# A change to a kernel

A Trainium2 kernel in raw Bass. Each change is traced through the code before it is run; then its result is given, and at the end why.

## The inputs

From the reference program:

~~~python
D_MODEL = 1024
BATCH = 1
SEQ = 512
DEPTH = 1
D_MIX = D_MODEL
ATTN_WIDTH = D_MIX // 2
HEAD_DIM = 64
N_HEADS = ATTN_WIDTH // HEAD_DIM
CONV_WIDTH = D_MIX - ATTN_WIDTH
CONV_GROUPS = CONV_WIDTH // HEAD_DIM
CONV_K = 31
D_IN = 3 * ATTN_WIDTH + N_HEADS + 2 * CONV_WIDTH
D_FF = int(math.ceil((8 * D_MODEL / 3) / 256) * 256)
Q_BLOCK = 128
N_MOD = 6
EPS = 1e-6
DEPTH_2 = 2
N_A_LAYERS = DEPTH_2 // 2
N_B_LAYERS = DEPTH_2 - N_A_LAYERS
M_EXPAND = 2
M_D_INNER = M_EXPAND * D_MODEL
M_HEADDIM = 64
M_HEADS = M_D_INNER // M_HEADDIM
M_GROUPS = 4
M_D_STATE = 128
M_D_CONV = 4
M_CHUNK = 128
M_CONV_DIM = M_D_INNER + 2 * M_GROUPS * M_D_STATE
M_IN_DIM = 2 * M_D_INNER + 2 * M_GROUPS * M_D_STATE + M_HEADS
SB_HEAD_DIM = 64
SB_HEADS = D_MODEL // SB_HEAD_DIM
SB_WIDTH = SB_HEADS * SB_HEAD_DIM
SB_BLOCK = 128
_drawn_inputs = setup_inputs
def setup_inputs(seed=0):
    out = dict(first_inputs(seed))
    for name, value in second_inputs(seed + 1).items():
        if name != "x":
            out[name + "_2"] = value
    return out
def setup_inputs(seed=0):
    import zlib
    import numpy as np
    out = dict(_drawn_inputs(seed))
    spreads = {}
    factors = {'conv_b': 8.0,
     'conv_ln_g': 3.706,
     'conv_ln_b': 8.0,
     'mix_pre_g': 2.847,
     'mix_post_g': 3.576,
     'ffn_pre_g': 2.721,
     'ffn_post_g': 4.053,
     'ada_b': 3.491,
     'ada_b_2': 4.789,
     'norm_g_2': 2.669,
     'm_conv_b_2': 8.0,
     'm_d_2': 11.914,
     'm_norm_g_2': 4.145,
     'kv_ada_b_2': 8.0,
     'kv_norm_g_2': 8.0}
    for name, (base, spread) in spreads.items():
        noise = np.random.default_rng([zlib.crc32(name.encode()), seed]).standard_normal(out[name].shape)
        drawn = base * np.exp(spread * noise) if base else spread * noise
        out[name] = __import__('jax').numpy.asarray(drawn.astype(out[name].dtype))
    for name, factor in factors.items():
        out[name] = (out[name] * factor).astype(out[name].dtype)
    return out
~~~

## The kernel

This version passes the check below. Parts that the changes do not touch are left out, as marked.

~~~python
from contextlib import ExitStack
import numpy as np
import concourse.bass as bass
from concourse import mybir
F32 = mybir.dt.float32
F32R = mybir.dt.float32r
ALU = mybir.AluOpType
ACT = mybir.ActivationFunctionType
AX = mybir.AxisListType
P = 128
S = 512
TB = S // P
D = 1024
KT = D // P
EPS = 1e-6
NEG = -1.0e30
AW = D // 2
HD = 64
H1 = AW // HD
CT = AW // P
CK = 31
DFF = 2816
FT = DFF // P
MI = 2 * D
MT = MI // P
MH = MI // HD
MG = 4
MN = 128
XT = (MI + 2 * MG * MN) // P
MK = 4
H2 = D // HD
SEGS = [("conv", CT), ("q1", AW // 256), ("k1", AW // 256), ("v1", AW // 256), ("wo", KT // 2),
        ("ffn_in", FT), ("ffn_out", FT // 2), ("xbc", XT // 2), ("z", MT // 2), ("m_out", MT // 2),
        ("k2", KT // 2), ("v2", KT // 2), ("q2", KT // 2), ("z2", KT // 2), ("sb_out", KT // 2)]
FIRST = {}
NPAN = 0
for _name, _n in SEGS:
    FIRST[_name] = NPAN
    NPAN += _n
COUNT = dict(SEGS)
MOD = dict(sh1=0, sc1=8, g1=16, sh2=24, sc2=32, g2=40, msh=48, msc=56, mg=64, kvsh=72, kvsc=80, ssh=88,
           ssc=96, sg=104)
NMOD = 112
NADA = NMOD // 2
ADA_C2 = 24
ADA_FIRST = 10
ADA_OWN = 8
VEC = {}
NVEC = 0
for _name, _n in [("c", KT), ("c2", KT), ("ada_b", NMOD), ("mix_pre", KT), ("mix_post", KT), ("ffn_pre", KT),
                  ("ffn_post", KT), ("conv_w", CT * CK), ("conv_b", CT), ("ln_g", CT), ("ln_b", CT),
                  ("norm2", 2 * KT), ("mconv_w", XT * MK), ("mconv_b", XT), ("m_norm", MT), ("m_d", MT),
                  ("kv_norm", KT), ("final", KT), ("b_f", 1), ("dt_bias", 1), ("a_log", 1)]:
    VEC[_name] = (NVEC, _n)
    NVEC += _n
CST = dict(ident=0, upper=1, neg_after=2, neg_from=3, ones=4)
def at(c, i):
    return c + 2 * i
def pairs(e, n, body):
    if n // 2 >= 2:
        with e.Fori(0, n // 2) as i:
            for u in range(2):
                body(i, u)
    else:
        for i in range(n // 2):
            for u in range(2):
                body(i, u)
    if n % 2:
        body(n // 2, 0)
def build(nc, x_in, panels, ada, vecs, cst, w_f, w_dt, x_kept, ac_rows, out):
    ctx = ExitStack()
    with ctx:
        def sem(name):
            return ctx.enter_context(nc.semaphore(name))
        def sbuf(scope, name, shape, dt=F32):
            return scope.enter_context(nc.sbuf_tensor(name, shape, dt))
# ... lines 77 to 81 left out
        hhi = sbuf(ctx, "hhi", [P, KT, S], F32R)
        hlo = sbuf(ctx, "hlo", [P, KT, S], F32R)
# ... lines 84 to 86 left out
        ada_raw = sbuf(ctx, "ada_raw", [P, 2, KT, 256])
# ... lines 88 to 91 left out
        cs = sbuf(ctx, "cs", [P, 2, KT])
# ... lines 93 to 95 left out
        ps = ctx.enter_context(nc.psum_tensor("ps", [P, 8, S], F32))
        MODB = 4
        ident = consts[:, CST["ident"], :]
        ones = consts[:, CST["ones"], :]
        ident_r = exact[:, CST["ident"], :]
        def v(name, i=None, n=None):
            a, w = VEC[name]
            if i is None:
                return vec[:, a:a + w]
            return vec[:, a + i:a + i + (n or 1)]
# ... lines 106 to 110 left out
        panels_used = sem("panels_used")
        pair_free = [sem("pair_free0"), sem("pair_free1")]
        ada_landed = [sem("ada_landed0"), sem("ada_landed1")]
# ... lines 114 to 116 left out
        acc_ready = sem("acc_ready")
        mod_done = sem("mod_done")
# ... lines 119 to 125 left out
        def load_panel(e, c, i):
            if c + (0 if isinstance(i, int) else 0) >= 2 or not isinstance(i, int):
                e.wait_ge(lo_split, at(c - 1, i))
            e.dma_start(raw[:, c % 2, :, :].rearrange("p t n -> p (t n)"),
                        panels[at(c, i)]).then_inc(w_landed[c % 2], 16)
        def load_ada(e, c, i):
            if c >= ADA_OWN + 2:
                e.wait_ge(acc_ready, at(c - 1, i))
            e.dma_start(ada_raw[:, c % 2, :, :].rearrange("p k n -> p (k n)"),
                        ada[at(c, i)]).then_inc(ada_landed[c % 2], 16)
        def split_hi(e, c, i):
            e.wait_ge(w_landed[c % 2], (c // 2 + i + 1) * 16)
            if c >= 2 or not isinstance(i, int):
                e.wait_ge(panels_used, at(c - 1, i))
            e.activation(whi[:, c % 2, :, :], raw[:, c % 2, :, :], ACT.Copy).then_inc(hi_split, 1)
        def split_lo(e, c, i):
            e.wait_ge(hi_split, at(c + 1, i))
            e.tensor_tensor(wlo[:, c % 2, :, :], raw[:, c % 2, :, :], whi[:, c % 2, :, :].bitcast(F32),
                            ALU.subtract).then_inc(lo_split, 1)
        def ada_reduce(e, c, i, sums=None):
            e.wait_ge(ada_landed[c % 2], (c // 2 + i + 1 - ADA_OWN // 2) * 16)
            which = 0 if c < ADA_C2 else 1
            e.tensor_tensor(ada_raw[:, c % 2, :, :], ada_raw[:, c % 2, :, :],
                            cs[:, which, :].unsqueeze(2).to_broadcast([P, KT, 256]),
                            ALU.mult).then_inc(ada_mul, 1)
            for width, before, done in ((4, ada_mul, ada_add), (2, ada_add, ada_add2), (1, ada_add2, acc_ready)):
                e.wait_ge(before, at(c + 1 - ADA_FIRST, i))
                if width == 1 and sums is None:
                    e.wait_ge(mod_done, at(c - 1, i))
                part = ada_raw[:, c % 2, 0:width, :]
                e.tensor_tensor((ada_acc[:, c % 2, :] if sums is None else sums).unsqueeze(1) if width == 1 else part, part,
                                ada_raw[:, c % 2, width:2 * width, :], ALU.add).then_inc(done, 1)
        def ada_columns(e, c, i):
            e.wait_ge(acc_ready, at(c + 1, i))
            for b in range(2):
                col = c * 2 + i * 4 + b
# ... lines 162 to 167 stand in the diff
            e.tensor_tensor(mod[:, lo:hi], ps[:, bank, lo:hi], v("ada_b")[:, lo:hi], ALU.add).then_inc(mod_read, 1)
        PASSES = ((whi, 0), (whi, 1), (wlo, 0))
        def in_panel(e, c, qc, i, src, by_token):
            e.wait_ge(lo_split, at(c + 1, i))
            e.wait_ge(pair_free[qc % 2], qc // 2 + 1 + i)
            for b in range(TB if by_token else 2):
                for k in range(KT):
                    for n, (w, part) in enumerate(PASSES):
                        flags = dict(start=(k == 0 and n == 0), stop=(k == KT - 1 and n == 2))
                        if by_token:
                            o = ps[:, 2 * (qc % 2) + b // 2, (b % 2) * 256:(b % 2) * 256 + 256]
                            mm = e.matmul(o, src[part][:, k, b * P:(b + 1) * P],
                                          w[:, c % 2, 2 * k:2 * k + 2, :], **flags)
                        else:
                            mm = e.matmul(ps[:, 2 * (qc % 2) + b, :], w[:, c % 2, 2 * k + b, :],
                                          src[part][:, k, :], **flags)
            mm.then_inc(panels_used, 1)
        def out_projection(e, name, parts, ready=None):
            c0, n = FIRST[name], COUNT[name]
            per = n // len(parts)
            def panel(c, i, src, k0, first, last):
                e.wait_ge(lo_split, at(c + 1, i))
# ... lines 190 to 197 left out
                mm.then_inc(panels_used, 1)
            for s, src in enumerate(parts):
                lo = 1 if s == 0 else 0
                hi = per - 1 if s == len(parts) - 1 else per
# ... lines 202 to 218 left out
        def stream(e, name, *, load=False, hi=False, lo=False, keep_last=0):
            c0, n = FIRST[name], COUNT[name]
            def step(i, u):
                if load:
                    load_panel(e, c0 + u + 4, i)
                if hi:
                    split_hi(e, c0 + u + 2, i)
                if lo:
                    split_lo(e, c0 + u + 2, i)
            ahead = 4 if load else 2
            whole = min(n, NPAN - ahead - c0)
            if whole == n:
                pairs(e, n - keep_last, step)
            else:
                for k in range(whole):
                    step(k // 2, k % 2)
        def out_block(name, parts):
            with nc.Block() as block:
                @block.sync
                def _(sp):
                    stream(sp, name, load=True, keep_last=1)
                @block.scalar
                def _(act):
                    act.activation(warm[:], ones[:, 0:1], ACT.Sqrt)
                    stream(act, name, hi=True, keep_last=1)
                @block.vector
                def _(dve):
                    stream(dve, name, lo=True, keep_last=1)
                @block.tensor
                def _(pe):
                    out_projection(pe, name, parts)
# ... lines 250 to 252 left out
        warm = sbuf(ctx, "warm", [P, 1])
        ORDER = [7, 6, 0, 1, 2, 3, 4, 5]
        def boundary(post, gate, targets, final=False, mods=None, room=None, panel=None, count=1, split=True,
# ... lines 256 to 263 left out
            with ExitStack() as tmp:
# ... lines 265 to 274 left out
                with nc.Block() as block:
                    if split and panel:
                        @block.sync
                        def _(sp):
                            load_panel(sp, panel[0] + 3, 0)
# ... lines 280 to 301 left out
                    def _(pe):
                        for s in norms:
# ... lines 304 to 310 left out
                            for j in range(KT):
                                pe.wait_ge(*n_("sq_ready", (KT if s and normed else 0) + j + 1))
                                pe.matmul(ps[:, bank, :], ones, sq[:, j % 3, :], start=j == 0,
                                          stop=j == KT - 1).then_inc(N["ss_used"], 1)
                            if late and s == 0:
                                a0, a1, sums = late
                                pe.wait_ge(*n_("std_ready", 1))
                                pe.wait_ge(acc_ready, a1)
# ... lines 319 to 325 stand in the diff
                            c, qc = panel
                            pe.wait_ge(pair_free[qc % 2], qc // 2 + 1)
                            pe.wait_ge(lo_split, c + 1)
# ... lines 329 to 339 left out
                            mm.then_inc(panels_used, 1)
                            for r in range(1, count):
                                in_panel(pe, c + r, qc + r, 0, (thi, tlo), False)
                    @block.vector
                    def _(dve):
                        if mods:
                            read_mod(dve, *mods)
                            dve.wait_ge(mod_read, read_counts[mods])
                        if normed:
                            dve.tensor_tensor(coef[:, 0, :], v(post), m(gate), ALU.mult).then_inc(N["coef_ready"], 1)
                        def target_coefs():
                            for t, (gain, sc, sh, thi, tlo) in enumerate(targets):
                                dve.scalar_tensor_tensor(out=coef[:, 1 + t, :], in0=m(sc), scalar=1.0, in1=gain,
                                                         op0=ALU.add, op1=ALU.mult).then_inc(N["coef_ready"], 1)
# ... lines 354 to 396 left out
                        for t, (gain, sc, sh, thi, tlo) in enumerate(targets):
                            if not t:
                                dve.wait_ge(*n_("coef_ready", normed + nt))
                            def lo(k):
                                n = t * KT + k
                                dve.wait_ge(*n_("hi_ready", n + 1))
                                dve.scalar_tensor_tensor(out=tlo[:, k, :], in0=h0[:, k % 2, :],
                                                         scalar=m(sh)[:, k:k + 1], in1=thi[:, k, :].bitcast(F32),
                                                         op0=ALU.add, op1=ALU.subtract).then_inc(N["lo_ready"], 1)
# ... lines 406 to 415 left out
                    if normed:
                        @block.gpsimd
                        def _(pool):
                            for j in range(0, KT, 2):
                                k = ORDER[j]
                                pool.wait_ge(*n_("scaled", j + 1))
                                pool.tensor_tensor(x[:, k, :], x[:, k, :], y[:, k, :],
                                                   ALU.add).then_inc(N["x_new0"], 1)
                    if final:
                        @block.sync
                        def _(sp):
                            for k in range(KT):
                                sp.wait_ge(*n_("out_ready", k + 1))
                                sp.dma_start(out[k], y[:, k, :]).then_inc(N["out_stored"], 16)
                            sp.wait_ge(N["out_stored"], 16 * KT)
            for name, n in (("y_kept", normed), ("sq_ready", KT * len(norms)), ("ss_used", KT * len(norms)),
                            ("std_ready", len(norms)), ("rs_ready", len(norms)), ("scaled", KT * normed), ("x_new0", KT // 2 * fresh),
# ... lines 433 to 439 stand in the diff
            dve.wait_ge(ws_ready, base + 2)
            dve.tensor_copy(whi_s[:, :, 0:n], raw_s[:, :, 0:n]).then_inc(ws_ready, 1)
            dve.wait_ge(ws_ready, base + 3)
            dve.tensor_tensor(wlo_s[:, :, 0:n], raw_s[:, :, 0:n], whi_s[:, :, 0:n].bitcast(F32),
                              ALU.subtract).then_inc(ws_ready, 1)
        def small_projection(pe, whi_s, wlo_s, ready):
            pe.wait_ge(ws_ready, ready)
            for k in range(KT):
                for n, (w, part) in enumerate(((whi_s, hhi), (whi_s, hlo), (wlo_s, hhi))):
# ... lines 449 to 483 left out
        with ExitStack() as seg:
# ... lines 485 to 519 left out
                def _(act):
                    act.wait_ge(setup, 32)
                    act.activation(cs[:].rearrange("p a b -> p (a b)"), vec[:, 0:2 * KT],
                                   ACT.Silu).then_inc(ada_chain, 1)
                    act.activation(exact[:], consts[:, 0:4, :], ACT.Copy)
                    act.wait_ge(x_landed, 16)
                    for k in range(KT):
                        if k >= 3:
                            act.wait_ge(xss, k - 2)
                        act.activation(xsq[:, k % 3, :], x[:, k, :], ACT.Square).then_inc(xsq_ready, 1)
                    act.wait_ge(xss, KT)
                    act.wait_ge(pair_free[0], 1)
                    act.activation(rs0[:], ps[:, 0, :], ACT.Sqrt, bias=eps[:, 0:1], scale=1.0 / D).then_inc(x_std, 1)
                    split_hi(act, 0, 0)
                    split_hi(act, 1, 0)
                @block.gpsimd
                def _(pool):
                    pool.wait_ge(ada_chain, 1)
                    for c in range(ADA_FIRST):
                        if BY[c] == "P":
                            pool.wait_ge(*landed(c))
                            pool.tensor_tensor(landing(c), landing(c),
                                               cs[:, 0, :].unsqueeze(2).to_broadcast([P, KT, 256]),
                                               ALU.mult).then_inc(first_mul, 1)
# ... lines 544 to 599 left out
            boundary("none", None, [(v("mix_pre"), "sc1", "sh1", hhi, hlo)], mods=(0, ADA_FIRST),
                     panel=(0, 0), split=False, given=rs0[:])
        with ExitStack() as kept:
            macc = sbuf(kept, "macc", [P, 8, 256])
            with ExitStack() as seg:
# ... lines 605 to 615 left out
                sel = sbuf(seg, "sel", [P, H1], F32R)
# ... lines 617 to 622 left out
                ncum = lsq[0:H1, 2, :]
# ... lines 624 to 628 left out
                A = {k: sem("a1_" + k) for k in ("tap", "sel", "lf", "nc_hi", "nc", "qkhi", "hfree",
# ... lines 630 to 633 left out
                a0, w0 = ADA_FIRST, FIRST["wo"]
                DENSE = 7
                scale = HD ** -0.5
                units = [divmod(n, TB) for n in range(NU)]
                PLACE = {4: 4, 5: 6, 6: 8, 7: 5, 8: 7, 9: 9}
# ... lines 639 to 646 stand in the diff
                    j = min(at_hand, key=lambda j: ((j, left[j] - 1) in TAPS[-1:], left[j]))
                    TAPS.append((j, left[j]))
                    left[j] += 1
                TAP_NO = {jt: n for n, jt in enumerate(TAPS)}
                def conv_taps(dve, n0, n1):
                    for n in range(n0, min(n1, len(TAPS))):
                        j, tap = TAPS[n]
                        w = v("conv_w", j * CK + tap)
                        src = u[:, j, tap:tap + S]
                        if tap == 0:
                            dve.tensor_scalar(cv[:, j, :], src, w, v("conv_b", j), ALU.mult,
                                              ALU.add).then_inc(A["tap"], 1)
                        else:
                            dve.wait_ge(A["tap"], TAP_NO[j, tap - 1] + 1)
                            dve.scalar_tensor_tensor(out=cv[:, j, :], in0=src, scalar=w, in1=cv[:, j, :],
                                                     op0=ALU.mult, op1=ALU.add).then_inc(A["tap"], 1)
                with nc.Block() as block:
# ... lines 664 to 673 stand in the diff
                                sp.dma_start(raw[:, j % 2, :, :].rearrange("p t n -> p (t n)"),
# ... lines 675 to 683 stand in the diff
                    def _(pe):
                        for c in range(1, DENSE):
# ... lines 686 to 693 stand in the diff
                            nw = max(nk, 2 * P)
                            if n == 0:
                                pe.wait_ge(pair_free[0], 4)
                                pe.wait_ge(pair_free[1], 4)
                                pe.wait_ge(A["nc"], 2)
                                pe.wait_ge(A["sel"], 3)
# ... lines 700 to 743 left out
                        def project(m):
                            H, r = divmod(m, KT)
                            name, c, b = HALVES[H]
                            if r == 0:
# ... lines 748 to 751 left out
                                else:
                                    pe.wait_ge(pair_free[0], 5)
# ... lines 754 to 765 left out
                            if r == KT - 1:
                                mm.then_inc(A["half"], 1)
                                if b == 1:
                                    pe.sem_inc(panels_used, 1)
# ... lines 770 to 776 left out
                        def mean():
                            pe.wait_ge(A["tap"], len(TAPS))
                            pe.wait_ge(mod_read, read_counts[(10, 12)])
                            for j in range(CT):
                                mm = pe.matmul(ps[:, 4, :], ones, cv[:, j, :], start=j == 0, stop=j == CT - 1)
                            mm.then_inc(A["mean"], 1)
                        def variance():
                            pe.wait_ge(A["centred"], CT)
                            for j in range(CT):
                                pe.wait_ge(A["sq"], j + 1)
                                mm = pe.matmul(ps[:, 4, :], ones, lsq[:, j, :], start=j == 0, stop=j == CT - 1)
# ... lines 788 to 793 stand in the diff
                                for _ in range(half):
                                    project(m)
                                    m += 1
# ... lines 797 to 838 left out
                    def _(act):
                        for s in range(DENSE):
                            pair = s % 2
# ... lines 842 to 912 left out
                        act.activation(lrs[:], ps[:, 4, :], ACT.Sqrt, bias=eps[:, 0:1], scale=1.0 / AW).then_inc(A["std"], 1)
                        split_hi(act, w0 + 2, 0)
                        act.wait_ge(panels_used, 10)
                        for j in range(CT):
                            act.wait_ge(A["scaled"], j + 1)
                            act.activation(lsq[:, j, :], cv[:, j, :], ACT.Silu, bias=v("ln_b", j)).then_inc(A["silu"], 1)
                            act.wait_ge(A["silu"], j + 1)
                            act.activation(hhi[:, CT + j, :], lsq[:, j, :], ACT.Copy).then_inc(A["chi"], 1)
                        act.activation(warm[:], ones[:, 0:1], ACT.Sqrt)
                        for r in range(3, 5):
                            split_hi(act, w0 + r, 0)
                    @block.vector
# ... lines 925 to 935 stand in the diff
                        for s in range(DENSE):
                            pair = s % 2
                            bank = ps[:, 2 * pair:2 * pair + 2, :]
                            if s < 4:
                                dve.wait_ge(sg_ready, s + 1)
                                ins = dve.tensor_tensor(u[:, s, CK - 1:], ps[:, 2 * pair, :], sg[:, pair, :], ALU.mult)
                                ins.then_inc(pair_free[pair], 1)
                                dve.wait_ge(pair_free[pair], s // 2 + 2)
                                if s == 0:
                                    dve.wait_ge(pad_ready, 1)
                            elif s == 4:
                                dve.wait_ge(A["qkhi"], 1)
                                dve.scalar_tensor_tensor(out=qlo[:, 0:2, :], in0=bank, scalar=scale,
                                                         in1=qhi[:, 0:2, :].bitcast(F32), op0=ALU.mult,
                                                         op1=ALU.subtract).then_inc(pair_free[pair], 1)
                            elif s == 5:
                                dve.wait_ge(A["qkhi"], 2)
                                dve.tensor_tensor(klo[:, 0:2, :], bank, khi[:, 0:2, :].bitcast(F32),
                                                  ALU.subtract).then_inc(pair_free[pair], 1)
# ... lines 955 to 957 left out
                            if s == 4:
# ... lines 959 to 968 left out
                                dve.tensor_tensor_scan(ncum, ones[0:H1, 0:1].to_broadcast([H1, S]), nlf, 0.0,
                                                       ALU.mult, ALU.add).then_inc(A["lf"], 1)
# ... lines 971 to 994 left out
                        for n in range(NU + 4):
# ... lines 996 to 1011 left out
                            if n == NU:
                                dve.wait_ge(A["mean"], 1)
                                for j in range(CT):
                                    dve.scalar_tensor_tensor(out=cv[:, j, :], in0=ps[:, 4, :], scalar=-1.0 / AW,
                                                             in1=cv[:, j, :], op0=ALU.mult,
                                                             op1=ALU.add).then_inc(A["centred"], 1)
                        assert done_taps >= len(TAPS)
# ... lines 1019 to 1024 left out
                        split_lo(dve, w0 + 2, 0)
                        for j in range(CT):
                            dve.wait_ge(A["chi"], j + 1)
                            dve.tensor_tensor(hlo[:, CT + j, :], lsq[:, j, :], hhi[:, CT + j, :].bitcast(F32),
                                              ALU.subtract).then_inc(A["clo"], 1)
                        for r in range(3, 5):
                            split_lo(dve, w0 + r, 0)
# ... lines 1032 to 1088 stand in the diff
            assert MH * TB == P
            dtq = sbuf(seg, "dtq", [P, P])
            acq = sbuf(seg, "acq", [P, P])
            state = sbuf(seg, "state", [P, MG, MI // MG])
            dt_seq = sem("dt_seq")
            rows_stored = sem("rows_stored")
# ... lines 1095 to 1101 stand in the diff
                wd_lo = sbuf(tmp, "wd_lo", [P, KT, P], F32R)
                dtt = sbuf(tmp, "dtt", [P, 4, P])
                one_row = sbuf(tmp, "one_row2", [P, P])
                aneg = sbuf(tmp, "aneg", [P, 2])
                tap0 = sem("tap0")
                taps = sem("taps")
                xs_ready = sem("xs_ready")
                with nc.Block() as block:
                    @block.sync
# ... lines 1111 to 1127 stand in the diff
                        def step(i, r):
                            pair = (q0 + r) % 2
                            act.wait_ge(panels_used, at(c0 + r + 1, i))
                            for b in range(2):
# ... lines 1132 to 1134 left out
                                act.activation(xbc[:, bass.ds(t, 1), :], ps[:, 2 * pair + b, :], ACT.Identity,
                                               bias=vec[:, bass.ds(bc, 1)],
                                               scale=vec[:, bass.ds(wc, 1)]).then_inc(tap0, 1)
                            split_hi(act, c0 + r + 2, i)
                            act.wait_ge(taps, 6 * r + 6 + i * 12)
                            for half in (1, 0):
                                both = xbc[:, bass.ds(2 * r + i * 4, 2), half * 256:half * 256 + 256]
                                act.activation(both, both, ACT.Silu).then_inc(xs_ready, 1)
                        pairs(act, 4, step)
# ... lines 1144 to 1146 left out
                    def _(dve):
# ... lines 1148 to 1150 left out
                        def step(i, r):
                            pair = (q0 + r) % 2
                            for s in range(1, MK):
                                for b in range(2):
# ... lines 1155 to 1160 left out
                                    ins = dve.scalar_tensor_tensor(
                                        out=xbc[:, bass.ds(t, 1), s:S], in0=ps[:, 2 * pair + b, 0:S - s],
                                        scalar=vec[:, bass.ds(wc, 1)], in1=xbc[:, bass.ds(t, 1), s:S],
                                        op0=ALU.mult, op1=ALU.add)
                                    ins.then_inc(taps, 1)
                            dve.wait_ge(taps, 6 * r + 6 + i * 12)
                            dve.sem_inc(pair_free[pair], 1)
                            split_lo(dve, c0 + r + 2, i)
                        pairs(dve, 4, step)
# ... lines 1170 to 1172 left out
                        dve.tensor_tensor(dtq[:], dtt[:, 2, :], dtt[:, 1, :], ALU.add).then_inc(dt_seq, 1)
                        dve.tensor_scalar(aneg[:, 1:2], aneg[:, 0:1], -1.0, None, ALU.mult).then_inc(dt_seq, 1)
                        dve.wait_ge(dt_seq, 4)
                        dve.tensor_scalar(dtt[:, 3, :], dtq[:], aneg[:, 1:2], None, ALU.mult).then_inc(dt_seq, 1)
                        dve.wait_ge(dt_seq, 5)
# ... lines 1178 to 1194 stand in the diff
            NN = TB * NB
            c0, q0, cm = FIRST["z"], 44, FIRST["m_out"]
            IN_LAYING = [4, 4, 4, 0]
# ... lines 1198 to 1220 left out
            def lo_part(dve, g):
                for t in range(4 * g, 4 * g + 4):
                    hi, lo = hi_lo(t)
                    dve.wait_ge(G["hi"], t + 1)
                    dve.tensor_tensor(lo, xbc[:, t, :], hi.bitcast(F32), ALU.subtract).then_inc(G["lo"], 1)
# ... lines 1226 to 1229 left out
            with ExitStack() as tmp:
# ... lines 1231 to 1251 left out
                with nc.Block() as block:
# ... lines 1253 to 1271 left out
                    def _(pe):
# ... lines 1273 to 1361 left out
                        def m_panel(k):
# ... lines 1363 to 1368 left out
                            for j in range(4):
                                parts = hi_lo(4 * g + j)
# ... lines 1371 to 1384 left out
                    def _(act):
# ... lines 1386 to 1389 left out
                        def take_z(p):
                            pair = (q0 + p) % 2
# ... lines 1392 to 1457 left out
                    def _(pool):
                        for n in range(NN):
                            c, b = n // NB, n % NB
                            pool.wait_ge(M["dec"], n + 1)
                            pool.wait_ge(M["cbm"], c + 1)
                            pool.tensor_tensor(dec[:, n % 2, :, :], dec[:, n % 2, :, :],
                                               cb[:, b // 2, :].unsqueeze(1).to_broadcast([P, HB, P]),
                                               ALU.mult).then_inc(M["mat"], 1)
# ... lines 1466 to 1556 left out
        with ExitStack() as seg:
# ... lines 1558 to 1569 left out
            c0, q0 = FIRST["k2"], 52
# ... lines 1571 to 1590 left out
            with nc.Block() as block:
                @block.sync
                def _(sp):
                    for r in range(2):
                        load_ada(sp, NADA - 2 + r, 0)
                    for j in range(4, 6):
                        sp.wait_ge(lo_split, c0 + j - 1)
                        sp.dma_start(raw[:, (c0 + j) % 2, :, :].rearrange("p t n -> p (t n)"),
                                     panels[place(j)]).then_inc(w_landed[(c0 + j) % 2], 16)
                    sp.dma_start(x_kept, x[:]).then_inc(x_stored, 16)
                    for j in range(6, 20):
                        sp.wait_ge(lo_split, c0 + j - 1)
                        sp.dma_start(raw[:, (c0 + j) % 2, :, :].rearrange("p t n -> p (t n)"),
                                     panels[place(j)]).then_inc(w_landed[(c0 + j) % 2], 16)
                    sp.wait_ge(B["t_done"], NU)
                    sp.wait_ge(B["olo"], KT)
                    sp.dma_start(x[:], x_kept).then_inc(x_back, 16)
                @block.gpsimd
                def _(pool):
                    for r in range(2):
                        ada_reduce(pool, NADA - 2 + r, 0)
                    for n in range(NU):
                        nk = (n % TB + 1) * P
                        pool.wait_ge(B["rest"], n + 1)
                        pool.tensor_tensor(sig[:, n % 3, :, 0:nk], sig[:, n % 3, :, 0:nk],
                                           rest[:, n % 2, :, S - nk + 1:S + 1], ALU.mult).then_inc(B["am"], 1)
                @block.tensor
                def _(pe):
# ... lines 1619 to 1667 left out
                    def project(n, kt):
                        mh, r = divmod(n, STEPS)
                        name, i, b, c = half_of(mh)
                        if r == 0 and kt == 0:
                            if b == 0:
                                pe.wait_ge(lo_split, c + 1)
                            if mh >= 2:
                                before, ib, _, _ = half_of(mh - 2)
# ... lines 1676 to 1749 left out
                def _(act):
                    for j in range(9):
                        pair = (q0 + j) % 2
# ... lines 1753 to 1809 left out
                def _(dve):
                    dve.memset(zero[:], 0.0).then_inc(B["zero"], 1)
                    dve.memset(rest[:, :, :, S:S + 1], 1.0).then_inc(B["zero"], 1)
                    for j in range(9):
                        pair = (q0 + j) % 2
# ... lines 1815 to 1892 left out
def kernel(**inputs):
# ... lines 1894 to 1916 left out
    vectors = dict(
# ... lines 1918 to 1921 left out
        norm2=_tiles(g["norm_g_2"]),
# ... lines 1923 to 1949 left out
~~~

## The check

Each version is built for the chip and then run in the instruction-level simulator with its race detector on. The run must end, and the outputs must be finite and agree with the reference within bounds. A version can fail by a data race, a semaphore race, a deadlock, NaN or inf, wrong values, a read of memory that it has not written, or a refusal by the build. The simulator fills memory that was never written with NaN and refuses most reads of bytes that still belong to an earlier tile.

## Change 1, to the kernel above

~~~diff
--- before.py
+++ after.py
@@ -162,6 +162,15 @@
                 mm = e.matmul(ps[:, MODB, col:col + 1] if isinstance(i, int) else ps[:, MODB, bass.ds(col, 1)],
                               ada_acc[:, c % 2, b * P:(b + 1) * P], ones[:, 0:1], start=True, stop=True)
             mm.then_inc(mod_done, 1)
+        def ada_direct(e, c):
+            e.wait_ge(ada_landed[c % 2], (c // 2 + 1 - ADA_OWN // 2) * 16)
+            which = 0 if c < ADA_C2 else 1
+            for b in range(2):
+                for k in range(KT):
+                    mm = e.matmul(ps[:, MODB, 2 * c + b:2 * c + b + 1], ada_raw[:, c % 2, k, b * P:(b + 1) * P],
+                                  cs[:, which, k:k + 1], start=k == 0, stop=k == KT - 1)
+            mm.then_inc(mod_done, 1)
+            e.sem_inc(acc_ready, 1)
         def read_mod(e, a0, a1, bank=MODB):
             e.wait_ge(mod_done, a1)
             lo, hi = 2 * a0, 2 * a1
@@ -319,7 +328,7 @@
                                 for a in range(a0, a1):
                                     for b in range(2):
                                         mm = pe.matmul(ps[:, 7, 2 * a + b:2 * a + b + 1],
-                                                       sums[:, a - a0, b * P:(b + 1) * P], ones[:, 0:1], start=True,
+                                                       sums(a)[:, b * P:(b + 1) * P], ones[:, 0:1], start=True,
                                                        stop=True)
                                     mm.then_inc(mod_done, 1)
                         if panel:
@@ -433,7 +442,7 @@
                             ("x_new1", KT // 2 * fresh), ("h0_ready", KT * nt), ("hi_ready", KT * nt),
                             ("lo_ready", KT * nt), ("coef_ready", nt + normed)):
                 done[name] += n
-        read_counts = {(0, ADA_FIRST): 1, (10, 12): 2, (12, 20): 3, (20, 42): 4, (42, 54): 5, (54, 56): 6}
+        read_counts = {(0, ADA_FIRST): 1, (10, 12): 2, (12, 20): 3, (20, 41): 4, (41, 54): 5, (54, 56): 6}
         def split_small(dve, whi_s, wlo_s, raw_s, n, base):
             for w in (whi_s, wlo_s):
                 dve.memset(w[:].bitcast(F32), 0.0).then_inc(ws_ready, 1)
@@ -639,8 +648,8 @@
                 HALVES = (("q", 7, 0), ("k", 8, 0), ("q", 7, 1), ("k", 8, 1), ("v", 9, 0), ("v", 9, 1))
                 PIECES = [4] * 8 + [5, 5, 6] + [0] * (NU - 11)
                 HALF_AT = {2: 0, 4: 1, 6: 2, 8: 3, 10: 4, 11: 5}
-                DENSE_TAPS = [10, 10, 10, 8, 4, 9, 10]
-                UNIT_TAPS = [4, 5] * 4 + [6] * 3 + [3] * 3 + [0] * 2
+                DENSE_TAPS = [11, 11, 11, 9, 5, 10, 11]
+                UNIT_TAPS = [4, 5] * 4 + [5] * 4 + [0] * 4
                 TAPS, left = [], {j: 0 for j in range(CT)}
                 for n in range(CT * CK):
                     at_hand = [j for j in left if left[j] < CK and n >= sum(DENSE_TAPS[:j])]
@@ -664,10 +673,12 @@
                     @block.sync
                     def _(sp):
                         sp.dma_start(wf_raw[:].rearrange("p k n -> p (k n)"), w_f).then_inc(small_landed, 16)
-                        order = ["w4", "a12", "w5", "a13", "w6", "w7", "w8", "w9", "w10", "w11", "w12", "a14", "w13", "a15",
+                        order = ["w4", "w5", "w6", "w7", "w8", "w9", "w10", "a12", "a13", "w11", "w12", "a14", "w13", "a15",
                                  "a16", "a17", "a18", "w14", "a19", "a20", "w15", "a21", "w16"]
                         for kind, j in ((one[0], int(one[1:])) for one in order):
                             if kind == "a":
+                                if j < 14:
+                                    sp.wait_ge(mod_done, j - 1)
                                 load_ada(sp, j, 0)
                             else:
                                 sp.wait_ge(lo_split, j - 1)
@@ -675,9 +686,12 @@
                                              panels[PLACE.get(j, j)]).then_inc(w_landed[j % 2], 16)
                     @block.gpsimd
                     def _(pool):
-                        for r in range(2):
-                            ada_reduce(pool, a0 + r, 0)
-                        pool.wait_ge(A["tap"], len(TAPS) - 16)
+                        pool.tensor_tensor(sel[:], ident[:, 0:H1], ident[:, 32:32 + H1], ALU.add).then_inc(A["sel"], 1)
+                        for r in (2, 3):
+                            pool.wait_ge(A["sel"], r - 1)
+                            pool.tensor_tensor(sel[:], sel[:].bitcast(F32), ident[:, 32 * r:32 * r + H1],
+                                               ALU.add).then_inc(A["sel"], 1)
+                        pool.wait_ge(A["tap"], len(TAPS))
                         for r in range(2, 10):
                             ada_reduce(pool, a0 + r, 0, macc[:, r - 2, :])
                     @block.tensor
@@ -686,8 +700,6 @@
                             in_panel(pe, c, c, 0, (hhi, hlo), c == 6)
                             if c == 2:
                                 small_projection(pe, wf_hi, wf_lo, 4)
-                            if c in (3, 4):
-                                ada_columns(pe, a0 + c - 3, 0)
                         def logits(n):
                             t, qb = units[n]
                             nk = (qb + 1) * P
@@ -788,6 +800,8 @@
                             mm.then_inc(A["var"], 1)
                         m = 0
                         for n in range(NU + 3):
+                            if n < 2:
+                                ada_direct(pe, a0 + n)
                             if n < NU:
                                 logits(n)
                                 half = (PIECES[n] + 1) // 2
@@ -925,11 +939,6 @@
                     def _(dve):
                         dve.memset(u[:, :, 0:CK - 1], 0.0).then_inc(pad_ready, 1)
                         dve.memset(ncx[:].bitcast(F32), 0.0).then_inc(pad_ready, 1)
-                        dve.tensor_tensor(sel[:], ident[:, 0:H1], ident[:, 32:32 + H1], ALU.add).then_inc(A["sel"], 1)
-                        for r in (2, 3):
-                            dve.wait_ge(A["sel"], r - 1)
-                            dve.tensor_tensor(sel[:], sel[:].bitcast(F32), ident[:, 32 * r:32 * r + H1],
-                                              ALU.add).then_inc(A["sel"], 1)
                         dve.wait_ge(small_landed, 16)
                         split_small(dve, wf_hi, wf_lo, wf_raw, H1, 0)
                         done_taps = 0
@@ -1032,57 +1041,85 @@
                         dve.sem_inc(pair_free[0], 1)
                         dve.sem_inc(pair_free[1], 2)
             boundary("mix_post", "g1", [(v("ffn_pre"), "sc2", "sh2", hhi, hlo)], panel=(FIRST["ffn_in"], 10),
-                     late=(12, 20, macc))
-        with ExitStack() as seg:
-            fhi = sbuf(seg, "fhi", [P, FT, S], F32R)
-            flo = sbuf(seg, "flo", [P, FT, S], F32R)
-            fg = sbuf(seg, "fg", [P, 2, S])
-            g_ready = sem("g_ready")
-            prod_ready = sem("prod_ready")
-            fhi_ready = sem("fhi_ready")
-            flo_ready = sem("flo_ready")
-            c0, q0, a0 = FIRST["ffn_in"], 10, 20
-            parts = [(0, ADA_C2 - a0), (ADA_C2 - a0, FT)]
-            with nc.Block() as block:
-                @block.sync
-                def _(sp):
-                    pairs(sp, FT, lambda i, r: (load_panel(sp, c0 + r + 4, i), load_ada(sp, a0 + r + 2, i)))
-                @block.gpsimd
-                def _(pool):
-                    for lo, hi in parts:
-                        pairs(pool, hi - lo, lambda i, r, lo=lo: ada_reduce(pool, a0 + lo + r, i))
-                @block.scalar
-                def _(act):
-                    def step(i, r):
-                        pair = (q0 + r) % 2
-                        act.wait_ge(panels_used, at(c0 + r + 1, i))
-                        act.activation(fg[:, pair, :], ps[:, 2 * pair, :], ACT.Silu).then_inc(g_ready, 1)
-                        split_hi(act, c0 + r + 2, i)
-                    pairs(act, FT, step)
-                @block.vector
-                def _(dve):
-                    def step(i, r):
-                        pair = (q0 + r) % 2
-                        t = r + i * 2
-                        dve.wait_ge(g_ready, at(r + 1, i))
-                        dve.tensor_tensor(fg[:, pair, :], ps[:, 2 * pair + 1, :], fg[:, pair, :],
-                                          ALU.mult).then_inc(prod_ready, 1)
-                        dve.wait_ge(prod_ready, at(r + 1, i))
-                        dve.tensor_copy(fhi[:, bass.ds(t, 1), :], fg[:, pair, :]).then_inc(fhi_ready, 1)
-                        dve.wait_ge(fhi_ready, at(r + 1, i))
-                        dve.tensor_tensor(flo[:, bass.ds(t, 1), :], fg[:, pair, :],
-                                          fhi[:, bass.ds(t, 1), :].bitcast(F32),
-                                          ALU.subtract).then_inc(pair_free[pair], 1)
-                        split_lo(dve, c0 + r + 2, i)
-                    pairs(dve, FT, step)
-                    read_mod(dve, 20, 42)
-                @block.tensor
-                def _(pe):
-                    pairs(pe, FT - 1, lambda i, r: (in_panel(pe, c0 + 1 + r, q0 + 1 + r, i, (hhi, hlo), False),
-                                                    ada_columns(pe, a0 + r, i)))
-                    ada_columns(pe, a0 + FT - 1, 0)
-            out_block("ffn_out", [(fhi, flo)])
-        boundary("ffn_post", "g2", [(v("norm2", 0, KT), "msc", "msh", hhi, hlo)], panel=(FIRST["xbc"], 32))
+                     late=(12, 20, lambda a: macc[:, a - 12, :]))
+        with ExitStack() as kept:
+            macc2 = sbuf(kept, "macc2", [P, 9, 256])
+            fg = sbuf(kept, "fg", [P, 2, S])
+            def sums(a):
+                if a < 50:
+                    return macc2[:, a - 41, :]
+                return fg[:, (a - 50) // 2, (a % 2) * 256:(a % 2) * 256 + 256]
+            with ExitStack() as seg:
+                fhi = sbuf(seg, "fhi", [P, FT, S], F32R)
+                flo = sbuf(seg, "flo", [P, FT, S], F32R)
+                g_ready = sem("g_ready")
+                prod_ready = sem("prod_ready")
+                fhi_ready = sem("fhi_ready")
+                flo_ready = sem("flo_ready")
+                c0, q0, a0 = FIRST["ffn_in"], 10, 20
+                parts = [(0, ADA_C2 - a0), (ADA_C2 - a0, FT - 1)]
+                with nc.Block() as block:
+                    @block.sync
+                    def _(sp):
+                        pairs(sp, FT - 1, lambda i, r: (load_panel(sp, c0 + r + 4, i), load_ada(sp, a0 + r + 2, i)))
+                        load_panel(sp, c0 + 5, (FT - 2) // 2)
+                    @block.gpsimd
+                    def _(pool):
+                        for lo, hi in parts:
+                            pairs(pool, hi - lo, lambda i, r, lo=lo: ada_reduce(pool, a0 + lo + r, i))
+                    @block.scalar
+                    def _(act):
+                        def step(i, r):
+                            pair = (q0 + r) % 2
+                            act.wait_ge(panels_used, at(c0 + r + 1, i))
+                            act.activation(fg[:, pair, :], ps[:, 2 * pair, :], ACT.Silu).then_inc(g_ready, 1)
+                            split_hi(act, c0 + r + 2, i)
+                        pairs(act, FT, step)
+                    @block.vector
+                    def _(dve):
+                        def step(i, r):
+                            pair = (q0 + r) % 2
+                            t = r + i * 2
+                            dve.wait_ge(g_ready, at(r + 1, i))
+                            dve.tensor_tensor(fg[:, pair, :], ps[:, 2 * pair + 1, :], fg[:, pair, :],
+                                              ALU.mult).then_inc(prod_ready, 1)
+                            dve.wait_ge(prod_ready, at(r + 1, i))
+                            dve.tensor_copy(fhi[:, bass.ds(t, 1), :], fg[:, pair, :]).then_inc(fhi_ready, 1)
+                            dve.wait_ge(fhi_ready, at(r + 1, i))
+                            dve.tensor_tensor(flo[:, bass.ds(t, 1), :], fg[:, pair, :],
+                                              fhi[:, bass.ds(t, 1), :].bitcast(F32),
+                                              ALU.subtract).then_inc(pair_free[pair], 1)
+                            split_lo(dve, c0 + r + 2, i)
+                        pairs(dve, FT, step)
+                        read_mod(dve, 20, 41)
+                    @block.tensor
+                    def _(pe):
+                        pairs(pe, FT - 1, lambda i, r: (in_panel(pe, c0 + 1 + r, q0 + 1 + r, i, (hhi, hlo), False),
+                                                        ada_columns(pe, a0 + r, i)))
+                c0 = FIRST["ffn_out"]
+                with nc.Block() as block:
+                    @block.sync
+                    def _(sp):
+                        for k in range(COUNT["ffn_out"] - 1):
+                            load_panel(sp, c0 + k + 4, 0)
+                            load_ada(sp, 43 + k, 0)
+                        load_ada(sp, 53, 0)
+                    @block.gpsimd
+                    def _(pool):
+                        for a in range(41, 54):
+                            ada_reduce(pool, a, 0, sums(a))
+                    @block.scalar
+                    def _(act):
+                        act.activation(warm[:], ones[:, 0:1], ACT.Sqrt)
+                        stream(act, "ffn_out", hi=True, keep_last=1)
+                    @block.vector
+                    def _(dve):
+                        stream(dve, "ffn_out", lo=True, keep_last=1)
+                    @block.tensor
+                    def _(pe):
+                        out_projection(pe, "ffn_out", [(fhi, flo)])
+            boundary("ffn_post", "g2", [(v("norm2", 0, KT), "msc", "msh", hhi, hlo)], panel=(FIRST["xbc"], 32),
+                     late=(41, 54, sums))
         with ExitStack() as seg:
             xbc, _, y2lo = shared_sbuf(seg, ("xbc", [P, XT, S], F32),
                                        [("y_place", [P, MT, S], F32), ("y2lo", [P, XT - MT, S], F32R)])
@@ -1095,7 +1132,7 @@
             x_stored = sem("x_stored")
             x_back = sem("x_back")
             G = {k: sem("g_" + k) for k in ("z", "gated", "sq", "ss", "std", "rs", "scaled", "hi", "lo")}
-            c0, q0, a0 = FIRST["xbc"], 32, 42
+            c0, q0 = FIRST["xbc"], 32
             with ExitStack() as tmp:
                 wd_raw = sbuf(tmp, "wd_raw", [P, KT, MH])
                 wd_hi = sbuf(tmp, "wd_hi", [P, KT, P], F32R)
@@ -1111,17 +1148,11 @@
                     def _(sp):
                         sp.dma_start(wd_raw[:].rearrange("p k n -> p (k n)"), w_dt).then_inc(small_landed, 16)
                         sp.dma_start(x_kept, x[:]).then_inc(x_stored, 16)
-                        pairs(sp, XT // 2 - 2, lambda i, r: (load_panel(sp, c0 + r + 4, i),
-                                                             load_ada(sp, a0 + r + 2, i)))
-                        for r in range(2):
-                            load_panel(sp, c0 + r + 4, XT // 4 - 1)
+                        pairs(sp, XT // 2, lambda i, r: load_panel(sp, c0 + r + 4, i))
                         sp.wait_ge(dt_seq, 6)
                         for c in range(TB):
                             sp.dma_start(ac_rows[:, c * P:(c + 1) * P],
                                          acq[c * MH:(c + 1) * MH, :]).then_inc(rows_stored, 16)
-                    @block.gpsimd
-                    def _(pool):
-                        pairs(pool, XT // 2, lambda i, r: ada_reduce(pool, a0 + r, i))
                     @block.scalar
                     def _(act):
                         act.activation(aneg[:, 0:1], v("a_log"), ACT.Exp).then_inc(dt_seq, 1)
@@ -1178,17 +1209,14 @@
                         dve.tensor_tensor_scan(acq[:], one_row[:], dtt[:, 3, :], 0.0, ALU.mult,
                                                ALU.add).then_inc(dt_seq, 1)
                         pairs(dve, XT // 2 - 4, lambda i, r: step(i, r + 4))
-                        read_mod(dve, 42, 54)
                     @block.tensor
                     def _(pe):
                         def step(i, r):
                             in_panel(pe, c0 + 1 + r, q0 + 1 + r, i, (hhi, hlo), False)
-                            ada_columns(pe, a0 + r, i)
                         step(0, 0)
                         step(0, 1)
                         small_projection(pe, wd_hi, wd_lo, 8)
                         pairs(pe, XT // 2 - 3, lambda i, r: step(i, 2 + r))
-                        ada_columns(pe, a0 + XT // 2 - 1, 0)
             GH = MH // MG
             HB = 4
             NB = MH // HB
~~~

### Trace

1. Hunks in order.
 - `ada_direct`: PE multiplies `ada_raw[:, c % 2]` by `cs` into `ps` bank 4, columns 2c and 2c+1; increments `mod_done` and, by `sem_inc`, `acc_ready`.
 - `boundary` late part: `sums[:, a - a0, ...]` becomes `sums(a)[...]`, output bank 7.
 - `read_counts`: key (20, 42) becomes (20, 41), and (42, 54) becomes (41, 54).
 - `DENSE_TAPS` and `UNIT_TAPS` are redistributed.
 - SP order: a12 and a13 move behind w10 and gain `mod_done` waits.
 - Pool: loses `ada_reduce` of 10 and 11, gains the `sel` build, and waits for all taps.
 - PE: `ada_columns` for 10 and 11 goes; `ada_direct` enters units 0 and 1.
 - DVE: the `sel` build leaves.
 - FFN: `kept` scope with `macc2` and `fg`; modulation panels up to 40 by columns, 41 to 53 by sums in the `ffn_out` block; late (41, 54).
 - xbc segment: its ada loads, reductions, columns and `read_mod` are removed.

2. `ada_direct` operands. `ada_raw` and `cs` are F32 in SBUF, the output is one fp32 column of bank 4. For c=10 the columns are 20 and 21; for c=11 they are 22 and 23. The k loop opens with `start=k == 0` for b=0, finishes that column, then opens b=1. The second start clears the bank's written bits, but the Trainium skill says bits are cleared and not data, and column 20 is complete by then. The arithmetic, a sum over k and over partitions of ada times cs, equals the old multiply, tree add and ones product. Closed.

3. Landing counts for `ada_direct`. c=10 waits `ada_landed[0]` for (5+1-4)*16 = 32, which covers a8 and a10; c=11 waits `ada_landed[1]` for 32, which covers a9 and a11. This agrees with `ada_reduce`'s formula at i=0. Closed.

4. Slot reuse. Could a12 overwrite slot 0 while PE reads a10? `e.sem_inc(acc_ready, 1)` is not attached to a matmul, so it need not mark completion. SP has `sp.wait_ge(mod_done, j - 1)`, which is 11 for a12, and `mm.then_inc(mod_done, 1)` is on the last matmul of a10. For a13 it is 12. Those lines order the overwrite.

5. `acc_ready` totals. From 10, PE brings it to 11 and 12. `load_ada` of a12 waits 11, of a13 waits 12, of a14 waits 13. The third increment must come from Pool's `ada_reduce(12)`. Does Pool get that far?

6. Pool's new stream: three `sel` additions with waits on 1 and 2, then `A["tap"]` at len(TAPS) = 4*31 = 124, then `ada_reduce(pool, 12, 0, macc[:, 0, :])`. The tap sums: 11+11+11+9+5+10+11 = 67 by a first tally; adding stepwise, 11, 22, 33, 42, 47, 57, 68. So dense is 68, and units give 36+20 = 56; the total is 124, and the closing assertion can hold. The number of unit entries stays 8+4+4 = 16, as 8+3+3+2 was.

7. `ada_reduce(12)` by hand. It waits `ada_landed[0]` for (6+1-4)*16 = 48, met by a12. It issues the multiply with `.then_inc(ada_mul, 1)`. Then `e.wait_ge(before, at(c + 1 - ADA_FIRST, i))` with before = `ada_mul` asks for 12+1-10 = 3. In the former version 10 and 11 went through `ada_reduce`, so 12's multiply was the third increment. Now both calls are deleted. `ada_direct` increments only `mod_done` and `acc_ready`. So `ada_mul` is 1 after 12's multiply, and 3 is asked.

8. Could another line supply the two missing increments? Those of the first ten panels that Pool multiplies use `first_mul` in the printed Pool code. The left-out lines are unchanged. Had they put extra counts on `ada_mul`, the former c=10 wait for 1 would have been met before its own multiply ended, and the in-place add would have raced in a version that passes. So before this segment the count is 0. Could later `ada_reduce` calls supply them? They follow on the same Pool queue behind the blocked wait. Pool stops with `ada_mul` at 1.

9. What hangs with it. `acc_ready` stays at 12. SP, after w12, reaches a14, whose `load_ada` waits `acc_ready` for 13, and never issues w13. The Block cannot end, and the following boundary's `pe.wait_ge(acc_ready, a1)` with a1=20 could not be met either. No schedule avoids it, because the count depends on no timing.

10. `sel` on Pool: the reads are `ident` in SBUF and its own earlier output, guarded by `A["sel"]` at 1 and 2; PE still waits 3. No PSUM operand appears, so the GpSimd ban on PSUM is respected.

11. Bank 4 use before the hang. `in_panel` uses banks 0 to 3. `mean()` writes bank 4 only after `mod_read` for (10, 12). The logits' banks and the place of `read_mod(dve, 10, 12)` are left out, so those stay open.

12. SP order up to a12: w10 waits `lo_split` 9, which covers panels 0 to 8; the split of panel 8 follows `panels_used` 7, reached by the dense panels. The added a12 and a13 waits need units 0 and 1 only. No cycle shows there.

13. FFN trips: SP pairs over 21 loads a22 first and a42 at i=10; the extra `load_panel(c0 + 5, 10)` is c0+25, equal to the former last panel. The `ffn_out` block loads 43 to 52 and then 53. Pool's parts cover 20 to 40. PE columns cover 20 to 40, so `read_mod(dve, 20, 41)` matches. `sums` maps 41..49 to `macc2` 0..8 and 50..53 to four halves of `fg`, whose earlier readers ended with the previous Block. The SBUF total cannot be formed from printed lines. These waits also carry the two-count deficit in `ada_mul`, but the run does not reach them.

14. Weighing: the missing `ada_mul` counts are certain on every schedule and block Pool in the attention segment. Nothing printed fails earlier. The forecast is that the run will stop with Pool waiting for `ada_mul` 3 and SP waiting for `acc_ready` 13: a deadlock.

Verdict before the run: it deadlocks (chance of passing: 3 in 100).

### Result

The version deadlocked.

~~~text
DeadlockException: Deadlock detected!
simulate(): machine quiescent with 19 timeline(s) still parked — deadlock:
  core 0 I-1724: parked on SemWait { wait: SyncWait { sync_type: semaphore, id: 103, ant_name: Some("lo_split"), wait_mode: sem_ge_imm, wait_value: Some(14), wait_reg: None }, receive_overhead_ns: 12 }
  core 0 I-2032: parked on SemWait { wait: SyncWait { sync_type: semaphore, id: 101, ant_name: Some("w_landed1"), wait_mode: sem_ge_imm, wait_value: Some(112), wait_reg: None }, receive_overhead_ns: 4 }
  core 0 I-2487: parked on SemWait { wait: SyncWait { sync_type: semaphore, id: 102, ant_name: Some("hi_split"), wait_mode: sem_ge_imm, wait_value: Some(14), wait_reg: None }, receive_overhead_ns: 7 }
  core 0 I-449: parked on SemWait { wait: SyncWait { sync_type: semaphore, id: 112, ant_name: Some("acc_ready"), wait_mode: sem_ge_imm, wait_value: Some(13), wait_reg: None }, receive_overhead_ns: 0 }
  core 0 I-483: parked on SemWait { wait: SyncWait { sync_type: semaphore, id: 109, ant_name: Some("ada_mul"), wait_mode: sem_ge_imm, wait_value: Some(3), wait_reg: None }, receive_overhead_ns: 35 }
[cut]
~~~

## Trying a fix

Step 7 found this fault: `I-483` waits for `ada_mul` 3, which has only panel 12's increment, and `I-449` for `acc_ready` 13. Every later `ada_reduce` wait on `ada_mul`, `ada_add` and `ada_add2` runs two high; lowering their shared expression by two mends all, without dummy increments.

~~~diff
--- before.py
+++ after.py
@@ -150,5 +150,5 @@
                             ALU.mult).then_inc(ada_mul, 1)
             for width, before, done in ((4, ada_mul, ada_add), (2, ada_add, ada_add2), (1, ada_add2, acc_ready)):
-                e.wait_ge(before, at(c + 1 - ADA_FIRST, i))
+                e.wait_ge(before, at(c - 1 - ADA_FIRST, i))
                 if width == 1 and sums is None:
                     e.wait_ge(mod_done, at(c - 1, i))
~~~

Panel 12 now asks each stage for 1, panel 20 for 9 and panel 54 for 43, which equal the increments of panels 12 onward. `acc_ready` keeps its numbering because `ada_direct` still supplies 11 and 12. The risk lies in the code the deadlock hid: the late sums of 41 to 53 in bank 7, and the order of Pool's first `acc_ready` increment after PE's second, which rests on left-out unit waits. The printed counts agree, so a pass is likely. Chance of passing: 82 in 100.

The patched version passed the check.

The run confirms that lowering the one wait expression by two cures the fault, for all three stages at once, since the same line serves them; the patched version was not run on a chip. It adds no order and gives up no part of the change. Three `sem_inc` of `ada_mul`, `ada_add` and `ada_add2` in `ada_direct` would be another place; that was not run. The race detector reported no fault in the order that the forecast leaves to left-out waits.

## Why change 1 failed

The rule, from the code: a wait's target must not exceed the increments that can precede it. `ada_reduce` computes its targets from the panel number, so they hold only while every panel from `ADA_FIRST` on passes through it or other code supplies the counts of those that do not. The kernel given first was protected by its Pool calls for 10 and 11. A chip would hang as well, since the missing increments do not depend on timing; not run.

The trace in hindsight. Step 7 decided it, and step 9 also foretold the park of SP. The "67 by a first tally" in step 6 is corrected there to 68, and 68+56 = 124.

Step 8 argued about left-out lines from the former version's pass; the park on `ada_mul` shows that too few other increments came. Step 11 left bank 4 order open, and step 13 the space total; the patched version's pass settles both only for the simulator and the build.

To carry over. When calls of a helper that counts its waits from a fixed index are replaced by another routine, list every semaphore the helper incremented and recompute the first remaining call's wait targets, not only those of the semaphores the new routine increments.
